# A change to a kernel

A Trainium2 kernel in raw Bass. Each change is traced through the code before it is run; then its result is given, and at the end why.

## The inputs

From the reference program:

~~~python
D_MODEL = 1024
BATCH = 1
SEQ = 1024
DEPTH = 1
MIX_WIDTH = D_MODEL
ATTN_HEAD_DIM = 64
ATTN_WIDTH = MIX_WIDTH // 2
ATTN_HEADS = ATTN_WIDTH // ATTN_HEAD_DIM
ATTN_KV_HEADS = ATTN_HEADS // 4
ATTN_KV_WIDTH = ATTN_KV_HEADS * ATTN_HEAD_DIM
WINDOW = 128
ATTN_BLOCK = 128
HGRN_KEY_DIM = 128
HGRN_WIDTH = MIX_WIDTH - ATTN_WIDTH
HGRN_HEADS = HGRN_WIDTH // HGRN_KEY_DIM
HGRN_VAL_DIM = HGRN_WIDTH // HGRN_HEADS
HGRN_KEY_WIDTH = HGRN_HEADS * HGRN_KEY_DIM
CHUNK = 64
IN_SPLITS = (ATTN_WIDTH, ATTN_KV_WIDTH, ATTN_KV_WIDTH, HGRN_KEY_WIDTH, HGRN_KEY_WIDTH, HGRN_WIDTH, HGRN_WIDTH)
IN_COLS = sum(IN_SPLITS)
IN_OFFSETS = tuple(int(s) for s in np.cumsum(IN_SPLITS)[:-1])
D_FF = ((8 * D_MODEL) // 3 + 255) // 256 * 256
CONV_WIDTH = 3
N_MOD = 6
EPS = 1e-6
POOL_WIDTH = D_MODEL // 2
POOL_WINDOWS = (2, 4, 8, 16)
N_POOL_GROUPS = len(POOL_WINDOWS)
POOL_GROUP_DIM = POOL_WIDTH // N_POOL_GROUPS
DIFF_HEAD_DIM = 64
N_DIFF_HEADS = D_MODEL // (4 * DIFF_HEAD_DIM)
def setup_inputs(seed=0):
    out = dict(first_inputs(seed))
    for name, value in second_inputs(seed + 1).items():
        if name != "x":
            out[name + "_2"] = value
    return out
def setup_inputs(seed=0):
    import zlib
    import numpy as np
    out = dict(_drawn_inputs(seed))
    spreads = {}
    factors = {'mix_norm_g': 3.098,
     'attn_sinks': 64.0,
     'attn_out_g': 9.968,
     'hgrn_lb_logits': 6.619,
     'hgrn_out_g': 5.482,
     'ffn_norm_g': 3.048,
     'conv_b': 8.0,
     'lam_q1_2': 5.934,
     'lam_k1_2': 5.034,
     'lam_q2_2': 64.0,
     'lam_k2_2': 64.0}
    for name, (base, spread) in spreads.items():
        noise = np.random.default_rng([zlib.crc32(name.encode()), seed]).standard_normal(out[name].shape)
        drawn = base * np.exp(spread * noise) if base else spread * noise
        out[name] = jnp.asarray(drawn.astype(out[name].dtype))
    for name, factor in factors.items():
        out[name] = (out[name] * factor).astype(out[name].dtype)
    return out
~~~

## The kernel

This version passes the check below. Parts that the changes do not touch are left out, as marked.

~~~python
import numpy as np
import concourse.bass as bass
from concourse import mybir
from concourse.alu_op_type import AluOpType as ALU
F32 = mybir.dt.float32
F32R = mybir.dt.float32r
U32 = mybir.dt.uint32
ACT = mybir.ActivationFunctionType
AX = mybir.AxisListType
P = 128
D = 1024
T = 1024
KD = D // P
NB = T // P
# ... lines 15 to 19 left out
HEADS = 4
DH = 64
WINDOWS = (2, 4, 8, 16)
LEVELS = 7
NEG = -1e30
FAR = 1e32
F_TINY = 2.0 ** -63
SLOPE_STEP = 2.0 ** (-8.0 / HEADS)
LAMBDA_INIT = 0.2
T_F, T_Q, T_I, T_G, T_QA, T_KA, T_VA = 0, 4, 8, 12, 16, 20, 21
IN_TILES = 22
T_LN = 22
ATTN_UNITS = 6
M_SHIFT, M_SCALE, M_GATE, M_SHIFT_F, M_SCALE_F, M_GATE_F = (8 * n for n in range(6))
ADA_CHUNK = 512
# ... lines 35 to 40 stand in the diff
for _name, _width in (("c", 8), ("ada_b", 48), ("mix_g", 8), ("b_in", 22), ("attn_g", 4), ("lb0", 4), ("lb1", 4),
                      ("hgrn_g", 4), ("ffn_g", 8), ("cw0", FT), ("cw1", FT), ("cw2", FT), ("cb", FT), ("final_g", 8),
                      ("pool_scale", 4), ("subln", 1), ("pre_g", 8), ("post_g", 8), ("fpre_g", 8), ("fpost_g", 8)):
    COLS[_name] = (_n, _width)
    _n += _width
NCOLS = _n
C_IDENT, C_AMASK, C_LMASK, C_DIST = 0, 128, 384, 384 + LEVELS * 64
C_CNT = C_DIST + T
NCONST = C_CNT + 4 * 16
U_IN, U_OUT = 0, IN_TILES
U_FFN1 = U_OUT + KD
U_POOL = U_FFN1 + 6 * FG
U_Q = U_POOL + 4
U_BR_A = U_Q + 4
U_KV = U_BR_A + 4
# ... lines 56 to 61 left out
def build(nc, wstream, x_t, ada, cols_d, const_d, sinks_d, lams_d, pool_mix, x_spill, out, upto=99):
# ... lines 63 to 80 left out
    eps = small("eps", 1)
# ... lines 82 to 91 left out
    rms = small("rms", 8)
    rinv = small("rinv", 8)
    ms3 = small("ms3", 8)
# ... lines 95 to 122 left out
    ada_first = at("ada_first", [P, ADA_FIRST, KD, ADA_CHUNK], F32, A0)
# ... lines 124 to 133 left out
    def xk(name, shape, dtype, kib):
        return at(name, shape, dtype, XW0 + int(kib * K))
    ada_rest = xk("ada_rest", [P, KD, ADA_CHUNK], F32, 4 * T_G)
    at_p = [xk(f"at_p{j}", [P, T], F32, 88 + 4 * j) for j in range(2)]
    at_pt_s = [xk("at_pt0", [P, T], F32, 96), xw[:, T_VA, :]]
    va_tok = xk("va_tok", [P, NB, P], F32, 100)
    at_qs = xk("at_qs", [P, HALF], F32, 104)
    at_ks = xk("at_ks", [P, 256], F32, 106)
    ada_acc4 = wk("ada_acc4", [P, ADA_FIRST, ADA_CHUNK], F32, 4)
    sq = [wk(f"sq{s}", [P, T], F32, 64 + 4 * s) for s in range(2)]
    sq_sum = wk("sq_sum", [P, T], F32, 0)
    sg = [wk(f"sg{s}", [P, T], F32, 4 + 4 * s) for s in range(2)]
    sg_sum = wk("sg_sum", [P, T], F32, 12)
    y_acc = wk("y_acc", [P, KD, T], F32, 4)
    conv_u = wk("conv_u", [P, T], F32, 32)
    silu_u = wk("silu_u", [P, T], F32, 36)
# ... lines 150 to 160 stand in the diff
    gate_b = xk("gate_b", [P, KD, T], F32, 48)
    df_kv = xk("df_kv", [P, HEADS, 2, T], F32, 52)
    df_e = [xk(f"df_e{c}", [P, T], F32, 84 + 4 * c) for c in range(2)]
    df_at = xk("df_at", [P, NB, P], F32, 92)
    df_k = xk("df_k", [P, T], F32, 96)
    gate_t = [xk(f"gate_t{s}", [P, HALF], F32, 100 + 2 * s) for s in range(2)]
    df_q = xk("df_q", [P, 2, P], F32, 104)
    vt = xk("vt", [P, 4, T], F32, 84)
    do_hi = xk("do_hi", [P, 4, T], F32R, 80)
    do_lo = xk("do_lo", [P, 4, T], F32R, 0)
    y2 = xk("y2", [P, KD, T], F32, 48)
    post_t = [wk(f"post_t{s}", [P, T], F32, 8 + 4 * s) for s in range(2)]
    mix_t = [wk(f"mix_t{s}", [P, T], F32, 64 + 4 * s) for s in range(2)]
    ps = [nc.alloc_psum_tensor(f"ps{s}", [P, T], F32) for s in range(4)]
    ident = const[:, C_IDENT:C_IDENT + P]
# ... lines 176 to 183 left out
    def sem(name):
        return nc.alloc_semaphore(name)
# ... lines 186 to 205 left out
    ada_first_ready = [sem(f"ada_first_ready{j}") for j in range(ADA_FIRST)]
    cond_ready, ones_ready, eps_ready = sem("cond_ready"), sem("ones_ready"), sem("eps_ready")
    ada_first_acc, ada_first_sum, mod_first = sem("ada_first_acc"), sem("ada_first_sum"), sem("mod_first")
    ada_rest_ready, ada_rest_acc, ada_rest_sum, mod_rest = (sem("ada_rest_ready"), sem("ada_rest_acc"),
                                                            sem("ada_rest_sum"), sem("mod_rest"))
    sq_ready, sq_added, stat_ready, rms_ready, rinv_ready, rb_ready = (
        sem("sq_ready"), sem("sq_added"), sem("stat_ready"), sem("rms_ready"), sem("rinv_ready"), sem("rb_ready"))
# ... lines 213 to 217 left out
        sem(n) for n in ("hg_k", "hg_b", "hg_d", "hg_qe", "hg_e", "hg_qem", "hg_kem", "hg_p"))
    hg_vs, hg_vt, hg_v, hg_kt, hg_ktok, hg_kv, hg_ss, hg_s, hg_cp, hg_dg, hg_dc, hg_o, hg_sq = (
        sem(n) for n in ("hg_vs", "hg_vt", "hg_v", "hg_kt", "hg_ktok", "hg_kv", "hg_ss", "hg_s", "hg_cp", "hg_dg",
                         "hg_dc", "hg_o", "hg_sq"))
# ... lines 222 to 224 left out
        sem(n) for n in ("at_q", "at_s", "at_m", "at_e", "at_t", "at_pt", "at_o", "at_done"))
    at_sq, at_on, at_ot = sem("at_sq"), sem("at_on"), sem("at_ot")
    mixed_hi, mixed_ready = sem("mixed_hi"), sem("mixed_ready")
    x_back = sem("x_back")
    out_free = sem("out_free")
    ffn = [{n: sem(f"ffn{b}_{n}") for n in ("conv0", "conv", "silu", "act", "hi", "act_ready", "dn_full",
                                            "dn_free")} for b in (1, 2)]
    fin_x, fin_ms, sg_ready, sg_added = sem("fin_x"), sem("fin_ms"), sem("sg_ready"), sem("sg_added")
    spilled = sem("spilled")
    pl_free, pl_w, pl_pooled, pl_mixed, pl_hi, pl_ready = (
        sem(n) for n in ("pl_free", "pl_w", "pl_pooled", "pl_mixed", "pl_hi", "pl_ready"))
    ba_full, ba_free = sem("ba_full"), sem("ba_free")
    gate_full, gate_tanh, gate_used = sem("gate_full"), sem("gate_tanh"), sem("gate_used")
    q_free, kv_free = sem("q_free"), sem("kv_free")
    vd_t, vd_ready, df_qs, df_s, df_m, df_ex, df_a, df_t, df_atr, df_pv, df_oc = (
        sem(n) for n in ("vd_t", "vd_ready", "df_qs", "df_s", "df_m", "df_ex", "df_a", "df_t", "df_atr",
                         "df_pv", "df_oc"))
# ... lines 242 to 249 stand in the diff
    fin_out, stored = sem("fin_out"), sem("stored")
    dve_chain, act_chain, pool_chain = sem("dve_chain"), sem("act_chain"), sem("pool_chain")
    block_cm = nc.Block()
    block = block_cm.__enter__()
    @block.sync
    def _(sp):
        def load_unit(u, s, first=False):
            if not first:
                sp.wait_ge(w_split, 2 * u - 2)
            sp.dma_start(raw[s][:, :], wstream[u, :, :]).then_inc(raw_ready[s], 16)
        def load_ada(j, first=False):
            if not first:
                sp.wait_ge(ada_rest_sum, j)
            sp.dma_start(ada_rest[:, :, :], ada[ADA_FIRST + j, :, :, :]).then_inc(ada_rest_ready, 16)
        sp.dma_start(cols[:, :], cols_d).then_inc(cols_ready, 16)
        for j in range(2):
# ... lines 266 to 273 stand in the diff
                load_unit(2 * i + s, s)
            load_ada(i)
        with sp.Fori(ADA_REST, UPTO.get(upto, UNITS) // 2) as i:
            for s in range(2):
                load_unit(2 * i + s, s)
    @block.gpsimd
    def _(pool):
        pool.memset(ones[:, :], 1.0).then_inc(ones_ready, 1)
        pool.memset(eps[:, :], EPS).then_inc(eps_ready, 1)
        def add_squares(src, total, ready, added, count):
            for k in range(KD):
                pool.wait_ge(ready, count + k + 1)
                if k == 0:
                    pool.tensor_copy(total[:, :], src[0][:, :]).then_inc(added, 1)
                else:
                    pool.wait_ge(added, count + k)
                    pool.tensor_tensor(total[:, :], total[:, :], src[k % 2][:, :], ALU.add).then_inc(added, 1)
        add_squares(sq, sq_sum, sq_ready, sq_added, 0)
        pool.wait_ge(ones_ready, 1)
        def split(u, s, i, first=False):
# ... lines 294 to 320 left out
        if upto < 3:
            return
        pool.wait_ge(hg_inv, 2)
        for g in range(HEADS):
            o_g = xw[:, T_QA + g, :].rearrange("p (n f) -> p n f", n=NB)
            pool.tensor_tensor(o_g, o_g, at_rinv[:, :].rearrange("p (n a) -> p n a", a=1).broadcast_to([P, NB, P]),
                               ALU.mult).then_inc(at_on, 1)
        def splits(first, end):
            with pool.Fori(first // 2, min(end, UPTO.get(upto, UNITS)) // 2) as i:
                for s in range(2):
                    split(2 * i + s, s, i)
        splits(IN_TILES + 2, U_POOL)
        if upto < 5:
            return
        add_squares(sg, sg_sum, sg_ready, sg_added, 0)
# ... lines 336 to 343 stand in the diff
            for k in range(nk):
                wsl = slice(off + k * P, off + (k + 1) * P)
                a, z = start and k == 0, stop and k == nk - 1
                for h in range(2):
                    sl = slice(h * HALF, (h + 1) * HALF)
                    pe.matmul(ps_out[:, sl], w_hi[s][:, wsl], hi[:, first_k + k, sl], start=a, stop=False)
                    pe.matmul(ps_out[:, sl], w_hi[s][:, wsl], lo[:, first_k + k, sl], start=False, stop=False)
                for h in range(2):
                    sl = slice(h * HALF, (h + 1) * HALF)
                    mm = pe.matmul(ps_out[:, sl], w_lo[s][:, wsl], hi[:, first_k + k, sl], start=False, stop=z)
            return mm
        def gemm_pair(i, u0, hi, lo, free):
            for s in range(2):
                pe.wait_ge(w_split, 2 * (2 * i + (u0 + s)) + 2)
                pe.wait_ge(free, 2 * i + (s + 1))
# ... lines 359 to 381 left out
        def gemm(units, u0, hi, lo, free, first=0):
            with pe.Fori(first, units // 2) as i:
                gemm_pair(i, u0, hi, lo, free)
        def branch(u0, hi, lo, full, free):
            with pe.Fori(0, 2) as i:
                for s in range(2):
                    pe.wait_ge(w_split, 2 * (2 * i + (u0 + s)) + 2)
                    for n in range(2):
                        pe.wait_ge(free, 4 * i + (2 * s + n + 1))
                        unit_tile(ps[n], s, 4, n * 4 * P, hi, lo).then_inc(unit_done if n else full, 1)
        def token_sums(dst, src):
            for j in range(NB):
                mm = pe.matmul(dst[:, j:j + 1], src[:, j * P:(j + 1) * P], ones[:, :], start=True, stop=True)
            return mm
        def spread(dst, src):
            for j in range(NB):
                mm = pe.matmul(dst[:, j * P:(j + 1) * P], src[:, j:j + 1].broadcast_to([P, P]), ident,
# ... lines 399 to 405 stand in the diff
        def transposes(dst, src, n=NB):
            for j in range(n):
                mm = pe.transpose(dst[:, j * P:(j + 1) * P], src[:, j * P:(j + 1) * P], ident)
            return mm
# ... lines 410 to 417 stand in the diff
        def ada_chunk(j):
            pe.wait_ge(ada_rest_acc, j + 1)
            for n in range(4):
                mm = pe.matmul(ps[3][:, HALF + n:HALF + n + 1], ada_rest[:, 0, n * P:(n + 1) * P], ones[:, :],
                               start=True, stop=True)
            mm.then_inc(ada_rest_sum, 1)
        pe.wait_ge(mod_first, 1)
        first_pair(U_IN, h_hi, h_lo, h_ready, 0)
        ada_chunk(0)
        with pe.Fori(1, ATTN_UNITS // 2) as i:
            gemm_pair(i, U_IN, h_hi, h_lo, in_free)
            ada_chunk(i)
        pe.wait_ge(in_free, 2 + 1)
        transposes(ps[2], xw[:, T_VA, :]).then_inc(va_t, 1)
        def fill(n, f):
# ... lines 433 to 437 left out
        def window(n, first=False, with_ada=False):
# ... lines 439 to 483 left out
        window(0, first=True, with_ada=True)
# ... lines 485 to 489 left out
        if upto < 2:
# ... lines 491 to 536 left out
        if upto < 3:
# ... lines 538 to 551 left out
        gemm(KD, U_OUT, h_hi, h_lo, out_free, first=1)
        norm(1)
        if upto < 5:
            return
        def ffn_phase(f, u0, hready):
# ... lines 557 to 564 left out
                        pe.wait_ge(w_split, 2 * unit + 2 * s + 2)
                    if n >= 2:
                        pe.wait_ge(f["dn_free"], 8 * i + (n - 9))
                    unit_tile(ps[2 + n % 2], s, 2, (n % 4) * 2 * P, act_hi, act_lo).then_inc(
                        unit_done if n % 4 == 3 else f["dn_full"], 1)
            first_pair(u0, h_hi, h_lo, h_ready, hready)
            for k in range(2):
                up(1, k, u0 + 2 + k)
            with pe.Fori(1, FG) as i:
                pe.wait_ge(f["act"], 2 * i - 1)
                for k in range(2):
                    up(0, k, 6 * i + (u0 + k - 2))
                down(i, 6 * i + u0)
                for k in range(2):
                    pe.wait_ge(f["dn_free"], 8 * i + (k - 1))
# ... lines 580 to 586 stand in the diff
        pe.wait_ge(rinv_ready, 4)
        spread(ps[2], rinv3).then_inc(rb_ready, 1)
        spread(ps[3], rinv).then_inc(rb_ready, 1)
        if upto < 6:
            return
        first_pair(U_POOL, h_hi, h_lo, h_ready, 2 * KD)
        gemm(4, U_POOL, h_hi, h_lo, pl_free, first=1)
        gemm(4, U_Q, h_hi, h_lo, q_free)
        pe.wait_ge(pl_w, 16)
        for g in range(4):
            pe.wait_ge(pl_pooled, g + 1)
            pe.wait_ge(pl_ready, g - 1) if g >= 2 else None
            for h in range(2):
                mm = pe.matmul(half(ps[2 + g % 2], h), pool_w[:, g, :], half(pool_d[:, g, :], h), start=True,
                               stop=True)
# ... lines 602 to 604 left out
        if upto < 7:
# ... lines 606 to 641 left out
                if i:
                    pe.wait_ge(df_oc, NB * h + i)
                for kc in range(i + 1):
                    mm = pe.matmul(ps[3][:, 0:P], df_at[:, kc, :], df_kv[:, h, 1, kc * P:(kc + 1) * P],
                                   start=(kc == 0), stop=(kc == i))
                mm.then_inc(df_pv, 1)
                if i + 1 < NB:
                    gate_half(h, i + 1)
        for h in range(HEADS):
            pe.wait_ge(df_on, h + 1)
            transposes(ps[h], qo[:, h, :]).then_inc(df_ot, 1)
        if upto < 8:
            return
        pe.wait_ge(do_ready, 4)
        branch(U_BR_B, do_hi, do_lo, bb_full, bb_free)
# ... lines 657 to 663 stand in the diff
        norm(6)
    @block.scalar
    def _(act):
        chain = Chain(act, act_chain)
        def root_table():
            act.wait_ge(eps_ready, 1)
            act.activation(warm[:, :], eps[:, :], ACT.Sqrt)
        def squares(n, src, ready, gain=None):
            root_table()
# ... lines 673 to 679 stand in the diff
                        act.wait_ge(sg_added, k - 1)
                    act.activation(sg[k % 2][:, :], src[:, k, :], ACT.Square, scale=gain(k)).then_inc(sg_ready, 1)
        def norm(n, src, ready, gain=None):
            squares(n, src, ready, gain)
            act.wait_ge(stat_ready, n + 1)
            act.activation(rms[:, :], ps[3][:, 0:NB], ACT.Sqrt, bias=eps[:, :], scale=1.0 / D).then_inc(rms_ready, 1)
        def norm_split(m, shift=None):
            for k in range(KD):
                act.wait_ge(nrm_scaled, KD * m + k + 1)
                act.activation(h_hi[:, k, :], sq[k % 2][:, :], ACT.Identity,
                               bias=(mod[:, shift + k:shift + k + 1] if shift is not None else 0.0)).then_inc(nrm_hi, 1)
        act.dma_start(const[:, :], const_d).then_inc(const_ready, 16)
        act.dma_start(sinks[:, :], sinks_d.partition_broadcast(P)).then_inc(sinks_loaded, 16)
        act.dma_start(lams[:, :], lams_d.partition_broadcast(P)).then_inc(lam_loaded, 16)
        act.wait_ge(cols_ready, 16)
        act.activation(cond[:, :], col("c", 0, 8), ACT.Silu).then_inc(cond_ready, 1)
        act.wait_ge(eps_ready, 1)
        norm(0, x, lambda k: act.wait_ge(x_ready[k // 4], 16))
# ... lines 698 to 703 left out
        for s, t in enumerate((T_VA, T_KA)):
            act.wait_ge(unit_done, U_IN + s + 1)
            act.activation(xw[:, t, :], ps[s][:, :], ACT.Identity, bias=col("b_in", t)).then_inc(in_free, 1)
        with act.Fori(1, ATTN_UNITS // 2) as i:
            for s in range(2):
                act.wait_ge(unit_done, 2 * i + (U_IN + s + 1))
                act.wait_ge(cols_ready, 16)
                act.activation(xw[:, 2 * i + (T_QA + s - 2), :], ps[s][:, :], ACT.Identity,
                               bias=colv("b_in")[:, 2 * i + (T_QA + s - 2), :]).then_inc(in_free, 1)
# ... lines 713 to 715 left out
        def window(n, first=False):
            lo = P if first else 0
            def exps(j):
                act.wait_ge(at_m, 2 * n + (j + 1))
                for g in range(HEADS):
                    part = at_p[j][:, g * 256 + lo:(g + 1) * 256]
                    act.activation(part, part, ACT.Exp, bias=at_neg[:, 4 * j + g:4 * j + g + 1],
# ... lines 723 to 727 left out
            def filled(f):
# ... lines 729 to 734 left out
                act.activation(xw[:, 2 * n + s, hf * HALF:(hf + 1) * HALF], half(ps[3], 1), ACT.Identity,
                               bias=colv("b_in")[:, 2 * n + s, :]).then_inc(fill_used, 1)
# ... lines 737 to 744 left out
        window(0, first=True)
# ... lines 746 to 751 left out
        for h in range(HEADS):
            act.activation(xw[:, T_F + h, :], xw[:, T_F + h, :], ACT.Identity, scale=one_minus_lb[:, h:h + 1],
                           bias=lb[:, h:h + 1]).then_inc(hg_act, 1)
        with act.Fori(ADA_BLOCKS, NB) as n:
            window(n)
        if upto < 2:
# ... lines 758 to 765 left out
        def finish(h):
# ... lines 767 to 769 left out
            for c in range(NB):
                sl = slice(c * P, (c + 1) * P)
                ins = act.activation(hb[:, 14, sl], ps[2][:, sl], ACT.Square, accum_out=hg_part[:, c:c + 1])
# ... lines 773 to 777 left out
        def head(h, first=False):
# ... lines 779 to 799 left out
        head(0, first=True)
        for n in range(NB):
            ins = act.activation(half(xw[:, T_KA + n // 2 % 2, :], n % 2).rearrange("p (g f) -> p g f", g=HEADS),
                                 o_blocks[:, n, :, :], ACT.Square, accum_out=at_ssq[:, n:n + 1])
# ... lines 804 to 811 left out
        if upto < 3:
# ... lines 813 to 816 left out
        act.activation(hg_rms[:, :], hg_ssq[:, :], ACT.Sqrt, bias=eps[:, :], scale=1.0 / P).then_inc(hg_root, 1)
        act.activation(at_rms[:, :], at_ssq[:, :], ACT.Sqrt, bias=eps[:, :], scale=1.0 / (4 * P)).then_inc(hg_root, 1)
        for h in range(HEADS):
# ... lines 820 to 822 left out
            act.activation(h_hi[:, 2 * h + 1, :], ps[2 + h % 2][:, :], ACT.Copy, scale=col("attn_g", h)).then_inc(mixed_hi, 1)
        if upto < 4:
            return
        norm(1, x, lambda k: act.wait_ge(out_free, 2 + k + 1))
        norm_split(1, M_SHIFT_F)
        if upto < 5:
            return
        def ffn_phase(f, conv, u0):
            def tile(i, t, tail=False):
                act.wait_ge(unit_done, u0 + 2 * t + 1 if tail else 6 * i + (u0 + 4 * t - 1))
                if conv:
                    act.wait_ge(cols_ready, 16)
                    act.activation(conv_u[:, :], ps[2 * t][:, :], ACT.Identity, scale=colv("cw2")[:, 2 * i + t, :],
                                   bias=colv("cb")[:, 2 * i + t, :]).then_inc(f["conv0"], 1)
# ... lines 837 to 845 left out
                tile(0, t, tail=True)
            with act.Fori(1, FG) as i:
                for t in range(2):
                    tile(i, t)
        ffn_phase(ffn[0], True, U_FFN1)
        norm(2, x, lambda k: act.wait_ge(ffn[0]["dn_free"], 8 * (FG - 1) + k + 1), gain=lambda k: col("final_g", k))
        act.wait_ge(fin_ms, 1)
        act.activation(rms3[:, :], ms3[:, :], ACT.Sqrt, bias=eps[:, :], scale=1.0 / D).then_inc(rms_ready, 1)
        norm_split(2)
        if upto < 6:
            return
        act.wait_ge(fin_x, KD)
        act.dma_start(x_spill, x).then_inc(spilled, 16)
        act.dma_start(pool_w[:, :, :], pool_mix).then_inc(pl_w, 16)
        act.sem_inc(pl_free, 2)
# ... lines 861 to 867 stand in the diff
        with act.Fori(0, 2) as i:
            for s in range(2):
                act.wait_ge(unit_done, 2 * i + (U_Q + s + 1))
                act.wait_ge(spilled, 16)
                act.activation(qo[:, 2 * i + s, :], ps[s][:, :], ACT.Copy, scale=DH ** -0.5).then_inc(q_free, 1)
        for g in range(4):
            act.wait_ge(pl_mixed, g + 1)
            act.activation(br_hi[:, g, :], ps[2 + g % 2][:, :], ACT.Copy, scale=col("pool_scale", g)).then_inc(pl_hi, 1)
        act.wait_ge(q_free, 2 + 4)
        act.sem_inc(ba_free, 2)
        with act.Fori(0, KD // 2) as i:
            for s in range(2):
                if s:
                    act.wait_ge(unit_done, i + (U_BR_A + 1))
                else:
                    act.wait_ge(ba_full, i + 1)
                act.wait_ge(spilled, 16)
                act.activation(gated[:, 2 * i + s, :], ps[s][:, :], ACT.Copy, scale=0.5).then_inc(ba_free, 1)
        if upto < 7:
# ... lines 887 to 901 left out
        with act.Fori(0, HEADS) as h:
            act.activation(df_k[:, :], df_kv[:, h, 0, :], ACT.Copy)
            act.activation(df_q[:, 0, :], qo[:, h, 0:P], ACT.Copy).then_inc(df_qs, 1)
            for i in range(NB):
                nk = (i + 1) * P
                act.wait_ge(df_m, NB * h + (i + 1))
                for c in range(2):
                    ins = act.activation(df_e[c][:, 0:nk], df_e[c][:, 0:nk], ACT.Exp, bias=df_neg[:, c:c + 1],
# ... lines 910 to 918 left out
                act.activation(gate_t[i % 2][:, :], half(ps[3], 1), ACT.Tanh, scale=0.5).then_inc(gate_tanh, 1)
# ... lines 920 to 923 left out
        for h in range(2, HEADS):
            for i in range(NB):
                sl = slice(i * P, (i + 1) * P)
                ins = act.activation(vt[:, h, sl], qo[:, h, sl], ACT.Square, accum_out=df_ssq[:, NB * h + i:NB * h + i + 1])
        ins.then_inc(df_sq, 1)
        act.wait_ge(df_sq, 2)
        act.activation(df_rms[:, :], df_ssq[:, :], ACT.Sqrt, bias=eps[:, :], scale=1.0 / P).then_inc(df_root, 1)
        if upto < 8:
            return
        act.wait_ge(lam_exp, 2)
        for h in range(HEADS):
            act.wait_ge(df_ot, h + 1)
            act.activation(do_hi[:, h, :], ps[h][:, :], ACT.Copy, scale=subln8[:, :]).then_inc(do_hi_ready, 1)
        for n in range(KD):
            act.wait_ge(bb_free, 2 + n + 1)
            act.activation(h_hi[:, n, :], gated[:, n, :], ACT.Copy).then_inc(mx_hi, 1)
        act.wait_ge(mx_ready, KD)
        act.dma_start(x, x_spill).then_inc(x_back2, 16)
        act.sem_inc(o2_free, 2)
        def out2_tile(k):
            act.wait_ge(unit_done, U_OUT2 + k + 1)
# ... lines 945 to 958 stand in the diff
    def _(dve):
        chain = Chain(dve, dve_chain)
        def add_square(n, k):
            m = KD * SQ_RUN[n]
            dve.wait_ge(sq_ready, m + k + 1)
# ... lines 964 to 970 stand in the diff
                add_square(n, k)
            dve.wait_ge(rms_ready, n + 1)
            dve.reciprocal(rinv[:, :], rms[:, :]).then_inc(rinv_ready, 1)
            dve.wait_ge(rb_ready, n + 1)
        def norm_split(m, src, gain, shift=None):
            def low(k):
                dve.wait_ge(nrm_hi, KD * m + k + 1)
                if shift is None:
                    ins = dve.tensor_tensor(h_lo[:, k, :], sq[k % 2][:, :], h_hi[:, k, :].bitcast(F32), ALU.subtract)
                else:
                    ins = dve.scalar_tensor_tensor(h_lo[:, k, :], sq[k % 2][:, :], mod[:, shift + k:shift + k + 1],
                                                   h_hi[:, k, :].bitcast(F32), ALU.add, ALU.subtract)
                ins.then_inc(h_ready, 1)
            for k in range(KD):
                if k >= 2:
                    low(k - 2)
                    dve.wait_ge(h_ready, KD * m + k - 1)
                dve.scalar_tensor_tensor(sq[k % 2][:, :], src[:, k, :], gain(k), ps[2][:, :], ALU.mult,
# ... lines 989 to 991 left out
        def ada_sum(dst, src, inc=None):
            w = ADA_CHUNK // 2
            for k in range(KD):
                for hh in range(2):
                    sl = slice(hh * w, (hh + 1) * w)
                    if k == 0:
                        ins = dve.tensor_scalar(dst[:, sl], src[:, k, sl], cond[:, 0:1], None, ALU.mult)
                    else:
                        chain.wait(1)
                        ins = dve.scalar_tensor_tensor(dst[:, sl], src[:, k, sl], cond[:, k:k + 1], dst[:, sl],
                                                       ALU.mult, ALU.add)
                    if inc is not None and k == KD - 1 and hh == 1:
                        ins.then_inc(inc, 1)
                    else:
                        chain.step(ins)
        dve.wait_ge(cols_ready, 16)
# ... lines 1008 to 1014 stand in the diff
        chain.step(dve.tensor_tensor(mod[:, 0:16], ps[3][:, 16:32], col("ada_b", 0, 16), ALU.add))
        chain.wait()
        dve.scalar_tensor_tensor(gain_m[:, :], mod[:, M_SCALE:M_SCALE + 8], 1.0, col("mix_g", 0, 8), ALU.add,
                                 ALU.mult).then_inc(mod_first, 1)
        dve.wait_ge(mod_first, 1)
        norm_split(0, x, lambda k: gain_m[:, k:k + 1], M_SHIFT)
        dve.wait_ge(lam_loaded, 16)
        chain.step(dve.tensor_tensor(one_minus_lb[:, :], col("lb0", 0, 4), col("lb1", 0, 4), ALU.subtract))
        chain.step(dve.tensor_tensor_reduce(lams[:, 0:64], lams[:, 0:64], lams[:, 64:128], 1.0, 0.0, ALU.mult,
                                            ALU.add, lam_s[:, 0:1]))
        dve.tensor_tensor_reduce(lams[:, 128:192], lams[:, 128:192], lams[:, 192:256], 1.0, 0.0, ALU.mult,
                                 ALU.add, lam_s[:, 1:2]).then_inc(lam_ready, 1)
        dve.wait_ge(lam_exp, 2)
        chain.step(dve.tensor_scalar(one_minus_lb[:, :], lb[:, :], -1.0, 1.0, ALU.mult, ALU.add))
        chain.step(dve.tensor_tensor(neg_lam[:, :], lam_s[:, 3:4], lam_s[:, 2:3], ALU.subtract))
        chain.step(dve.tensor_scalar(subln8[:, :], col("subln"), 1.0 - LAMBDA_INIT, None, ALU.mult))
        chain.wait()
        chain.step(dve.tensor_scalar(neg_lam[:, :], neg_lam[:, :], -LAMBDA_INIT, None, ALU.add))
# ... lines 1033 to 1035 left out
        def ada_products(j):
            dve.wait_ge(ada_rest_ready, 16 * j + 16)
            ada_sum(ada_rest[:, 0, :], ada_rest, ada_rest_acc)
        def ada_mod(j):
            dve.wait_ge(ada_rest_sum, j + 1)
            dve.tensor_tensor(mod_v[:, j, :], ps[3][:, HALF:HALF + 4], ada_b_v[:, j, :], ALU.add).then_inc(mod_rest, 1)
# ... lines 1042 to 1056 left out
        def window(n, first=False, with_ada=False):
# ... lines 1058 to 1063 left out
            for j in range(2):
                hd = slice(4 * j, 4 * j + 4)
                dve.wait_ge(at_s, 2 * n + (j + 1))
                chain.step(dve.tensor_tensor(p_v[j][:, :, lo:], ps[j][:, :].rearrange("p (g t) -> p g t", g=HEADS)[:, :, lo:],
                                             amask[:, :, lo:].broadcast_to([P, HEADS, w]), ALU.add))
                chain.wait()
                chain.step(dve.tensor_reduce(at_max[:, hd], p_v[j][:, :, lo:], AX.X, ALU.max))
# ... lines 1071 to 1077 left out
            for j in range(2):
                hd = slice(4 * j, 4 * j + 4)
                dve.wait_ge(at_e, 2 * n + (j + 1))
                chain.step(dve.tensor_tensor(at_sum[:, hd], at_sum[:, hd], at_es[:, hd], ALU.add))
# ... lines 1082 to 1091 left out
        window(0, first=True, with_ada=True)
# ... lines 1093 to 1097 left out
        dve.scalar_tensor_tensor(gain_f[:, :], mod[:, M_SCALE_F:M_SCALE_F + 8], 1.0, col("ffn_g", 0, 8), ALU.add,
# ... lines 1099 to 1103 left out
        if upto < 2:
# ... lines 1105 to 1136 left out
        def state_step(h, c):
# ... lines 1138 to 1142 left out
            ins = dve.scalar_tensor_tensor(state[:, (c + 1) * P:(c + 2) * P], state[:, c * P:(c + 1) * P],
                                           chunk_decay[:, c:c + 1], ps[2][:, c * P:(c + 1) * P], ALU.mult, ALU.add)
# ... lines 1145 to 1150 left out
        with dve.Fori(0, HEADS) as h:
            chain.enter(h, NB - 2)
            dve.tensor_scalar(k_f, xw[:, T_F + h, :], -1.0, 1.0, ALU.mult, ALU.add).then_inc(hg_k, 1)
            dve.wait_ge(g_ready, h + 1)
            dve.tensor_tensor_scan(b_c, resets, xw[:, T_LN + h, :], 0.0, ALU.mult, ALU.add).then_inc(hg_b, 1)
# ... lines 1156 to 1186 left out
        if upto < 3:
# ... lines 1188 to 1217 left out
        if upto < 4:
# ... lines 1219 to 1224 left out
        for n in range(KD):
            dve.wait_ge(unit_done, U_OUT + n + 1)
            dve.scalar_tensor_tensor(x[:, n, :], ps[n % 2][:, :], gate_m[:, n:n + 1], x[:, n, :],
                                     ALU.mult, ALU.add).then_inc(out_free, 1)
            if n:
                add_square(1, n - 1)
        norm(1)
        norm_split(1, x, lambda k: gain_f[:, k:k + 1], M_SHIFT_F)
        if upto < 5:
            return
        def ffn_phase(f, conv, u0, last_norm, residual):
            def product(i, t, first=False):
                u, v = ps[2 * t], ps[2 * t + 1]
                if conv:
                    dve.wait_ge(f["conv0"], 2 * i + (t + 1))
                    chain.step(dve.scalar_tensor_tensor(conv_u[:, 1:], u[:, 0:T - 1], colv("cw1")[:, 2 * i + t, :],
                                                        conv_u[:, 1:], ALU.mult, ALU.add))
                    chain.wait()
                    dve.scalar_tensor_tensor(conv_u[:, 2:], u[:, 0:T - 2], colv("cw0")[:, 2 * i + t, :],
                                             conv_u[:, 2:], ALU.mult, ALU.add).then_inc(f["conv"], 1)
# ... lines 1245 to 1275 left out
        ffn_phase(ffn[0], True, U_FFN1, 2,
                  lambda n, acc: dve.scalar_tensor_tensor(x[:, n, :], acc[:, :], gate_f[:, n:n + 1], x[:, n, :],
                                                          ALU.mult, ALU.add))
        add_square(2, KD - 1)
        chain.step(dve.tensor_tensor(gain_3[:, :], col("final_g", 0, 8), col("pre_g", 0, 8), ALU.mult))
        dve.wait_ge(rms_ready, 3)
        dve.reciprocal(rinv[:, :], rms[:, :]).then_inc(rinv_ready, 1)
        dve.wait_ge(rinv_ready, 3)
        chain.step(dve.tensor_tensor(ms3[:, :], rinv[:, :], rinv[:, :], ALU.mult))
        chain.wait()
        dve.tensor_tensor(ms3[:, :], ms3[:, :], ps[3][:, NB:2 * NB], ALU.mult).then_inc(fin_ms, 1)
        dve.wait_ge(rms_ready, 4)
        chain.step(dve.reciprocal(rinv3[:, :], rms3[:, :]))
        chain.wait()
        dve.tensor_tensor(rinv3[:, :], rinv3[:, :], rinv[:, :], ALU.mult).then_inc(rinv_ready, 1)
        dve.wait_ge(rb_ready, 3)
        norm_split(2, x, lambda k: gain_3[:, k:k + 1])
        dve.wait_ge(rb_ready, 4)
# ... lines 1294 to 1296 left out
        if upto < 6:
            return
        dve.wait_ge(pl_free, 2 + 4)
        for g, w in enumerate(WINDOWS):
            p = pool_p[:, g, :]
# ... lines 1302 to 1304 left out
            for r in range(g + 1):
# ... lines 1306 to 1309 left out
                chain.step(dve.tensor_tensor(dst[:, sh:], src[:, sh:], src[:, 0:T - sh], ALU.add))
# ... lines 1311 to 1315 left out
            dve.tensor_tensor(pool_d[:, g, 0:16], edge, p[:, 0:16], ALU.subtract)
            dve.scalar_tensor_tensor(pool_d[:, g, 16:], src[:, 16:], 1.0 / w, p[:, 16:], ALU.mult,
# ... lines 1318 to 1322 left out
        if upto < 7:
            return
        dve.wait_ge(vd_ready, 4)
        bias = const[:, C_DIST:C_DIST + T]
# ... lines 1327 to 1331 left out
        def diff_head(h, gate):
            for i in range(NB):
# ... lines 1334 to 1339 left out
                for c in range(2):
                    chain.step(dve.tensor_tensor_reduce(df_e[c][:, 0:nk], ps[c][:, 0:nk], bias[:, T - nk:T], 1.0,
                                                        -3e38, ALU.add, ALU.max, df_max[:, c:c + 1]))
# ... lines 1343 to 1354 left out
                dve.scalar_tensor_tensor(df_e[0][:, 0:nk], df_e[1][:, 0:nk], df_ratio[:, :], df_e[0][:, 0:nk],
                                         ALU.mult, ALU.add).then_inc(df_a, 1)
                dve.wait_ge(gate_tanh, NB * h + (i + 2))
                gate(4 * h + i // 2, i % 2, gate_t[i % 2]).then_inc(gate_used, 1)
            chain.step(dve.tensor_scalar(bias, bias, SLOPE_STEP, None, ALU.mult))
            diff_out(h, NB - 1)
            dve.wait_ge(df_oc, NB * h + NB)
        def gate_a(n, hf, t):
            sl = slice(hf * HALF, (hf + 1) * HALF)
            return dve.scalar_tensor_tensor(gated[:, n, sl], t[:, :], 1.0, gated[:, n, sl], ALU.add, ALU.mult)
        def gate_b_tile(n, hf, t):
            return dve.tensor_scalar(gate_b[:, n - KD, hf * HALF:(hf + 1) * HALF], t[:, :], 1.0, None, ALU.add)
        for first, gate in ((0, gate_a), (HEADS // 2, gate_b_tile)):
# ... lines 1368 to 1371 left out
        for h in range(2):
            for i in range(NB):
                sl = slice(i * P, (i + 1) * P)
                ins = dve.tensor_tensor_reduce(vt[:, h, sl], qo[:, h, sl], qo[:, h, sl], 1.0, 0.0, ALU.mult, ALU.add,
# ... lines 1376 to 1384 left out
        if upto < 8:
# ... lines 1386 to 1390 left out
        dve.sem_inc(bb_free, 2)
        def mixed_low(n):
            dve.wait_ge(mx_hi, n + 1)
            dve.tensor_tensor(h_lo[:, n, :], gated[:, n, :], h_hi[:, n, :].bitcast(F32),
                              ALU.subtract).then_inc(mx_ready, 1)
        for n in range(KD):
            if n % 2:
                dve.wait_ge(unit_done, U_BR_B + n // 2 + 1)
            else:
                dve.wait_ge(bb_full, n // 2 + 1)
            chain.step(dve.scalar_tensor_tensor(mix_t[n % 2][:, :], ps[n % 2][:, :], 0.5, gate_b[:, n, :], ALU.mult,
                                                ALU.mult))
            chain.wait()
            dve.tensor_tensor(gated[:, n, :], gated[:, n, :], mix_t[n % 2][:, :], ALU.add).then_inc(bb_free, 1)
            if n:
# ... lines 1406 to 1425 stand in the diff
            return
        dve.memset(y_acc[:, :, :], 0.0).then_inc(y_zero, 1)
        dve.wait_ge(y_zero, 1)
        ffn_phase(ffn[1], False, U_FFN2, 6,
                  lambda n, acc: dve.tensor_tensor(y_acc[:, n, :], y_acc[:, n, :], acc[:, :], ALU.add))
        norm(6)
        post(1, y_acc, "fpost_g", sq)
    block_cm.__exit__(None, None, None)
def constants():
    t = np.zeros((P, NCONST), np.float32)
    r = np.arange(P)
    t[:, C_IDENT:C_IDENT + P] = np.eye(P)
    rel = P + r[:, None] - np.arange(2 * P)[None, :]
    t[:, C_AMASK:C_AMASK + 2 * P] = np.where((rel >= 0) & (rel < P), 0.0, NEG)
    for lv in range(LEVELS):
# ... lines 1441 to 1454 left out
def branch_units(w):
    u = up_units(w)
    return u.reshape(KD // 2, 2, P, HALF).transpose(0, 2, 1, 3).reshape(KD // 2, P, D)
def ffn_units(first, second, down):
    a, b = up_units(first), up_units(second)
    d = down.reshape(FG, 2, P, 2, 4, P).transpose(0, 3, 2, 4, 1, 5).reshape(FT, P, D)
# ... lines 1461 to 1464 left out
def kernel(**inputs):
# ... lines 1466 to 1468 left out
    heads = np.arange(D // 2).reshape(2, HEADS, DH).transpose(1, 0, 2).reshape(-1)
# ... lines 1470 to 1483 left out
    assert wstream.shape == (UNITS, P, D)
# ... lines 1485 to 1491 left out
    arrays = {
        "wstream": wstream,
        "x_t": v["x"][0].T.reshape(KD, P, T).transpose(1, 0, 2),
        "ada": v["ada_w"][0].reshape(KD, P, ADA_FIRST + ADA_REST, ADA_CHUNK).transpose(2, 1, 0, 3),
# ... lines 1496 to 1510 left out
    return np.ascontiguousarray(y.transpose(1, 0, 2).reshape(D, T).T).reshape(1, T, D)
~~~

## The check

Each version is built for the chip and then run in the instruction-level simulator with its race detector on. The run must end, and the outputs must be finite and agree with the reference within bounds. A version can fail by a data race, a semaphore race, a deadlock, NaN or inf, wrong values, a read of memory that it has not written, or a refusal by the build. The simulator fills memory that was never written with NaN and refuses most reads of bytes that still belong to an earlier tile.

## Change 1, to the kernel above

~~~diff
--- before.py
+++ after.py
@@ -35,6 +35,7 @@
 ADA_FIRST = 4
 ADA_REST = 8
 SQ_RUN = {0: 0, 1: 1, 2: 2, 4: 3, 5: 4, 6: 5}
+ADD_RUN = {0: 0, 1: 1, 2: 2, 4: 3, 6: 4}
 ADA_BLOCKS = ADA_REST - 3
 COLS = {}
 _n = 0
@@ -150,11 +151,11 @@
     act_f = wk("act_f", [P, T], F32, 40)
     act_hi = wk("act_hi", [P, 2, T], F32R, 44)
     act_lo = wk("act_lo", [P, 2, T], F32R, 52)
-    pool_p = xk("pool_p", [P, 4, T], F32, 16)
     gated = xk("gated", [P, KD, T], F32, 16)
     br_hi = xk("br_hi", [P, 4, T], F32R, 48)
     br_lo = xk("br_lo", [P, 4, T], F32R, 64)
-    pool_d = xk("pool_d", [P, 4, T], F32, 80)
+    pool_d = xk("pool_d", [P, 4, T], F32, 32)
+    pool_p = xk("pool_p", [P, 4, T], F32, 80)
     pool_s = [xk(f"pool_s{s}", [P, T], F32, 96 + 4 * s) for s in range(2)]
     pool_w = xk("pool_w", [P, 4, P], F32, 104)
     qo = xk("qo", [P, 4, T], F32, 0)
@@ -242,8 +243,8 @@
     df_sq, df_root, df_on, df_ot = (sem(n) for n in ("df_sq", "df_root", "df_on", "df_ot"))
     do_hi_ready, do_ready = sem("do_hi_ready"), sem("do_ready")
     bb_full, bb_free, mx_hi, mx_ready = (sem(n) for n in ("bb_full", "bb_free", "mx_hi", "mx_ready"))
-    o2_free, x_back2, post_scaled, post_added = (
-        sem(n) for n in ("o2_free", "x_back2", "post_scaled", "post_added"))
+    o2_free, x_back2, post_scaled, post_even, post_odd, tile_sums = (
+        sem(n) for n in ("o2_free", "x_back2", "post_scaled", "post_even", "post_odd", "tile_sums"))
     lam_ready, lam_exp = sem("lam_ready"), sem("lam_exp")
     lam_loaded, sinks_loaded = sem("lam_loaded"), sem("sinks_loaded")
     y_zero = sem("y_zero")
@@ -266,8 +267,8 @@
             sp.dma_start(x[:, 4 * j:4 * j + 4, :], x_t[:, 4 * j:4 * j + 4, :]).then_inc(x_ready[j], 16)
         for j in range(ADA_FIRST):
             sp.dma_start(ada_first[:, j, :, :], ada[j, :, :, :]).then_inc(ada_first_ready[j], 16)
-            if j % 2:
-                load_unit(j // 2, j // 2, first=True)
+            if j >= ADA_FIRST - 2:
+                load_unit(j - 2, j - 2, first=True)
         load_ada(0, first=True)
         with sp.Fori(1, ADA_REST) as i:
             for s in range(2):
@@ -336,8 +337,15 @@
         splits(U_POOL, U_FFN2 + 2)
         if upto < 8:
             return
-        add_squares(sq, sq_sum, sq_ready, sq_added, KD * SQ_RUN[5])
+        pool.wait_ge(x_back2, 16)
+        def post_odd_tiles(m, tmp):
+            for k in range(1, KD, 2):
+                pool.wait_ge(post_scaled, KD * m + k + 1)
+                pool.tensor_tensor(x[:, k, :], x[:, k, :], tmp[k % 2][:, :], ALU.add).then_inc(post_odd, 1)
+        post_odd_tiles(0, post_t)
         splits(U_FFN2 + 2, UNITS)
+        if upto >= 9:
+            post_odd_tiles(1, sq)
     @block.tensor
     def _(pe):
         def unit_tile(ps_out, s, nk, off, hi, lo, first_k=0, start=True, stop=True):
@@ -399,7 +407,7 @@
                                start=True, stop=True)
             return mm
         def norm(n):
-            pe.wait_ge(sq_added, KD * (SQ_RUN[n] + 1))
+            pe.wait_ge(sq_added, KD * (ADD_RUN[n] + 1))
             token_sums(ps[3], sq_sum).then_inc(stat_ready, 1)
             pe.wait_ge(rinv_ready, n + 1)
             spread(ps[2], rinv).then_inc(rb_ready, 1)
@@ -410,8 +418,9 @@
         pe.wait_ge(ones_ready, 1)
         pe.wait_ge(const_ready, 16)
         norm(0)
-        pe.wait_ge(ada_first_acc, 1)
         for j in range(16):
+            if j % 4 == 0:
+                pe.wait_ge(ada_first_acc, j // 4 + 1)
             mm = pe.matmul(ps[3][:, 16 + j:17 + j], ada_acc4[:, j // 4, (j % 4) * P:(j % 4 + 1) * P], ones[:, :],
                            start=True, stop=True)
         mm.then_inc(ada_first_sum, 1)
@@ -580,7 +589,7 @@
                     up(1, k, 6 * i + (u0 + 2 + k))
             down(FG, u0 + 6 * FG - 2)
         ffn_phase(ffn[0], U_FFN1, KD)
-        pe.wait_ge(sq_added, KD * (SQ_RUN[2] + 1))
+        pe.wait_ge(sq_added, KD * (ADD_RUN[2] + 1))
         token_sums(ps[3], sq_sum)
         pe.wait_ge(sg_added, KD)
         token_sums(ps[3][:, NB:], sg_sum).then_inc(stat_ready, 2)
@@ -657,7 +666,11 @@
         first_pair(U_OUT2, h_hi, h_lo, mx_ready, 0, dst=(ps[2], ps[3]))
         gemm(KD, U_OUT2, h_hi, h_lo, o2_free, first=1)
         norm(4)
-        norm(5)
+        for k in range(KD):
+            pe.wait_ge(sq_ready, KD * SQ_RUN[5] + k + 1)
+            token_sums(ps[3][:, NB * (k + 1):], sq[k % 2]).then_inc(tile_sums, 1)
+        pe.wait_ge(rinv_ready, 6)
+        spread(ps[2], rinv).then_inc(rb_ready, 1)
         if upto < 9:
             return
         ffn_phase(ffn[1], U_FFN2, 3 * KD)
@@ -673,7 +686,7 @@
             for k in range(KD):
                 ready(k)
                 if k >= 2:
-                    act.wait_ge(sq_added, KD * SQ_RUN[n] + k - 1)
+                    act.wait_ge(sq_added, KD * ADD_RUN[n] + k - 1)
                 act.activation(sq[k % 2][:, :], src[:, k, :], ACT.Square).then_inc(sq_ready, 1)
                 if gain is not None:
                     if k >= 2:
@@ -861,7 +874,7 @@
         with act.Fori(0, 2) as i:
             for s in range(2):
                 act.wait_ge(unit_done, 2 * i + (U_POOL + s + 1))
-                act.wait_ge(spilled, 16)
+                act.wait_ge(eps_ready, 1)
                 act.activation(pool_p[:, 2 * i + s, :], ps[s][:, :], ACT.Copy).then_inc(pl_free, 1)
         act.wait_ge(pl_free, 2 + 4)
         act.sem_inc(q_free, 2)
@@ -945,14 +958,21 @@
             act.activation(y2[:, k, :], ps[k % 2 if k >= 2 else 2 + k][:, :], ACT.Copy).then_inc(o2_free, 1)
             act.wait_ge(o2_free, 2 + k + 1)
         norm(4, y2, out2_tile)
-        norm(5, x, lambda k: act.wait_ge(post_added, k + 1))
+        root_table()
+        for k in range(KD):
+            act.wait_ge(post_odd if k % 2 else post_even, k // 2 + 1)
+            if k >= 2:
+                act.wait_ge(tile_sums, k - 1)
+            act.activation(sq[k % 2][:, :], x[:, k, :], ACT.Square).then_inc(sq_ready, 1)
+        act.wait_ge(stat_ready, 6)
+        act.activation(rms[:, :], ms3[:, :], ACT.Sqrt, bias=eps[:, :], scale=1.0 / D).then_inc(rms_ready, 1)
         norm_split(3)
         if upto < 9:
             return
         ffn_phase(ffn[1], False, U_FFN2)
         norm(6, y_acc, lambda k: act.wait_ge(ffn[1]["dn_free"], 8 * (FG - 1) + k + 1))
         for k in range(KD):
-            act.wait_ge(post_added, KD + k + 1)
+            act.wait_ge(post_odd if k % 2 else post_even, KD // 2 + k // 2 + 1)
             act.dma_start(out[:, k, :], x[:, k, :]).then_inc(stored, 16)
         act.wait_ge(stored, 16 * KD)
     @block.vector
@@ -964,7 +984,7 @@
             if k == 0:
                 dve.tensor_copy(sq_sum[:, :], sq[0][:, :]).then_inc(sq_added, 1)
             else:
-                dve.wait_ge(sq_added, m + k)
+                dve.wait_ge(sq_added, KD * ADD_RUN[n] + k)
                 dve.tensor_tensor(sq_sum[:, :], sq_sum[:, :], sq[k % 2][:, :], ALU.add).then_inc(sq_added, 1)
         def norm(n, added=KD - 1):
             for k in range(added, KD):
@@ -1008,7 +1028,7 @@
         dve.wait_ge(cond_ready, 1)
         for j in range(ADA_FIRST):
             dve.wait_ge(ada_first_ready[j], 16)
-            ada_sum(ada_acc4[:, j, :], ada_first[:, j, :, :], ada_first_acc if j == ADA_FIRST - 1 else None)
+            ada_sum(ada_acc4[:, j, :], ada_first[:, j, :, :], ada_first_acc)
             if j == ADA_FIRST - 2:
                 norm(0, added=KD)
         dve.wait_ge(ada_first_sum, 1)
@@ -1406,20 +1426,22 @@
                 mixed_low(n - 1)
         mixed_low(KD - 1)
         def post(m, y, gain, tmp):
+            def add(k):
+                dve.wait_ge(post_scaled, KD * m + k + 1)
+                dve.tensor_tensor(x[:, k, :], x[:, k, :], tmp[k % 2][:, :], ALU.add).then_inc(post_even, 1)
             for k in range(KD):
                 if k >= 2:
-                    dve.wait_ge(post_added, KD * m + k - 1)
+                    dve.wait_ge(post_odd if k % 2 else post_even, KD // 2 * m + k // 2)
                 dve.scalar_tensor_tensor(tmp[k % 2][:, :], y[:, k, :], col(gain, k), ps[2][:, :], ALU.mult,
                                          ALU.mult).then_inc(post_scaled, 1)
-                if k:
-                    dve.wait_ge(post_scaled, KD * m + k)
-                    dve.tensor_tensor(x[:, k - 1, :], x[:, k - 1, :], tmp[(k - 1) % 2][:, :],
-                                      ALU.add).then_inc(post_added, 1)
-            dve.wait_ge(post_scaled, KD * m + KD)
-            dve.tensor_tensor(x[:, KD - 1, :], x[:, KD - 1, :], tmp[(KD - 1) % 2][:, :], ALU.add).then_inc(post_added, 1)
+                if k % 2:
+                    add(k - 1)
         norm(4, added=0)
         dve.wait_ge(x_back2, 16)
         post(0, y2, "post_g", post_t)
+        dve.wait_ge(tile_sums, KD)
+        dve.tensor_reduce(ms3[:, :], ps[3][:, NB:NB * (KD + 1)].rearrange("p (k j) -> p j k", k=KD), AX.X,
+                          ALU.add).then_inc(stat_ready, 1)
         norm(5, added=KD)
         norm_split(3, x, lambda k: col("fpre_g", k))
         if upto < 9:
~~~

### Trace

1. The hunks in order.
   - `ADD_RUN` is a second run table for `sq_added`, without run 5.
   - `pool_d` moves from 80 to 32 KiB of the xk region, and `pool_p` from 16 to 80.
   - `post_added` gives way to `post_even`, `post_odd` and `tile_sums`.
   - SP loads weight units 0 and 1 after ada chunks 2 and 3.
   - Pool drops its run-5 `add_squares`, waits `x_back2`, and adds odd tiles of x in both posts.
   - PE waits `ada_first_acc` per chunk. Run 5 becomes per-tile `token_sums` into ps[3] columns 8 to 71.
   - ACT waits `eps_ready` instead of `spilled` before `pool_p`, and has new run-5 squares and new output waits.
   - DVE increments `ada_first_acc` every chunk, adds even tiles, and reduces ps[3] into `ms3`.

2. SP: j=2 calls `load_unit(0, 0)` and j=3 calls `load_unit(1, 1)`. These are the same units and slots, each without a wait as before, so only the time changes.

3. Ada chunks. `ada_sum` puts the increment on k=7, hh=1; the hh=0 op is stepped just before it on the same queue. PE at j=0, 4, 8, 12 waits 1, 2, 3, 4 and reads `ada_acc4[:, j // 4, ...]`, the chunk just finished. Does dropping a chain step break `chain.wait(1)`? The next chunk's k=0 pair is stepped, and k=1 depends only on that pair. `ada_products` already uses the same form repeatedly with an increment.

4. Can PE now write ps[3] columns 16 to 31 while another engine is in that bank? ACT reads ps[3][:, 0:8] for run 0. PE's `norm(0)` waits `rinv_ready` 1, which follows `rms_ready` 1, so that read is over. DVE reads columns 16:32 only after `ada_first_sum`. DVE's `norm(0, added=KD)` at j=2 waits `rb_ready` 1, which PE raises before it waits for any chunk, so there is no cycle.

5. The pool buffers, 16 KiB each. `pool_p` now covers 80 to 96 and `pool_s` starts at 96, so they abut. `br_lo` ends at 80. `pool_d` covers 32 to 48 and overlaps `gated` tiles 4 to 7. Could a `gated` write hit `pool_d` while PE reads it? ACT passes `act.wait_ge(pl_mixed, g + 1)` up to 4 before its first `gated` write, and PE's matmuls complete in program order.

   Later users of 80 to 96 are `df_kv`'s end, `vt`, `df_e` and `do_hi`. They belong to a phase after `pl_mixed` 4, and PE reached that count only through `pl_pooled` 4, which follows DVE's reads of `pool_p`.

6. Is dropping `spilled` before `pool_p` safe? x is 32 KiB, and its address line is left out. `qo` at 0 to 16 and `gated` at 16 to 48 keep the `spilled` wait; `br_hi` at 48 has none. That suggests x sits low in this region, clear of 80 to 96. If x were at 16 to 48, DVE's `pool_d` writes would race with the spill DMA, because DVE has no `spilled` wait. At 0 to 32 nothing overlaps. No printed line fixes the address. `qo`'s guard at 0 to 16 fits the second layout, so no fault can be shown. Of the earlier tenants of 80 to 96, tiles 20, 21 and `at_p` belong to attention work that precedes `fin_x`.

7. Post, m=0. DVE does STT 0 and STT 1 (`post_scaled` 2), then add(0) waits 1 and raises `post_even` 1. Pool k=1 waits 2 and raises `post_odd` 1. For k=2 DVE waits `post_even` 1, so `tmp[0]` is free; for k=3 it waits `post_odd` 1, so `tmp[1]` is free. For k=7 it waits `post_odd` 3, which is tile 5. Pool's last wait is 8. With m=1 the DVE waits are 4 + k//2 and Pool's 8 + k + 1, consistent with totals 4 and 4 from the first post. Each semaphore has one producer. Pool handles fp32 SBUF operands only, and waits for `x_back2` itself.

8. Does Pool's new blocking starve PE of weights? The splits up to `U_FFN2 + 2` come before it, covering OUT2 and the first FFN2 pair. The removed `add_squares` blocked at the same place. The second call comes after the last split.

9. Run 5 squares. ACT tile k waits `post_even` or `post_odd` at k//2 + 1; tile 7 waits `post_odd` 4. For k≥2 it waits `tile_sums` k-1, so PE has read tile k-2 from that slot. `sq_ready` stood at 32 after runs 0, 1, 2 and 4; PE waits 33 to 40. Tile 0's overwrite of `sq[0]` follows run 4's adds, which `stat_ready` 5 already covers.

10. PE writes columns 8(k+1)+j: 8 to 15 first, 64 to 71 last, all inside one 512-column bank. Each matmul is its own start/stop. The Trainium skill says `first_mm` clears the bits, not the data, so earlier sums survive. ACT's run-4 read of columns 0:8 ended before `rinv_ready` 5. DVE's reduce waits `tile_sums` 8, and meanwhile its post reads ps[2], another bank. The view of columns 8 to 72 as (k j) → j k is [P, 8, 8]; reduced over k it gives `ms3` [P, 8], and one PSUM input is legal. The sum equals the old total up to rounding.

11. Counts: `stat_ready` is 5 after run 4, 6 from DVE's reduce, and 7 from PE in run 6, with the producers ordered through rms, rinv and rb. `rms_ready`, `rinv_ready` and `rb_ready` reach 6. DVE's `norm(5, added=KD)` has an empty add loop, so `ADD_RUN[5]` is never looked up. Run 6: `sq_ready` base 40, `sq_added` base 32. ACT k=2 waits 33, the copy of tile 0; the last add waits 39. PE waits 8·5=40, which matches.

12. Does the memset of `y_acc` (4 to 36) hit `post_t` (8 to 16) while Pool reads it? DVE waited `tile_sums` 8, which needs the square of tile 7, hence `post_odd` 4. The same wait frees both `sq` slots before `norm_split(3)`. In the second post, Pool's x writes follow DVE's `post_scaled`, which is later than `norm_split(3)`. Output DMAs wait 4 + k//2 + 1 on the right parity, the last being 8.

13. The semaphore total grows by two, and the full list is not printed. The riskiest new access is `pool_d` at 32 to 48. Its `gated` overlap is closed by `act.wait_ge(pl_mixed, g + 1)`, and its relation to x rests on an unprinted address. All counts and orders traced agree, so the forecast is a pass, with a data race at x as the residual risk.

Verdict before the run: it passes the check (chance of passing: 85 in 100).

### Result

The version passed the check.

## Why change 1 passed

A near version deadlocked:

~~~text
DeadlockException: Deadlock detected!
simulate(): machine quiescent with 47 timeline(s) still parked — deadlock:
  core 0 I-4799: parked on SemWait { wait: SyncWait { sync_type: semaphore, id: 196, ant_name: Some("ffn2_dn_free"), wait_mode: sem_ge_imm, wait_value: Some(84), wait_reg: None }, receive_overhead_ns: 29 }
  core 0 I-4817: parked on De
~~~

From that version to this one (the hunks that bear on the fault; 2 others are left out):

~~~diff
--- before.py
+++ after.py
@@ -36,4 +36,5 @@
 ADA_REST = 8
 SQ_RUN = {0: 0, 1: 1, 2: 2, 4: 3, 5: 4, 6: 5}
+ADD_RUN = {0: 0, 1: 1, 2: 2, 4: 3, 6: 4}
 ADA_BLOCKS = ADA_REST - 3
 COLS = {}
@@ -407,5 +408,5 @@
             return mm
         def norm(n):
-            pe.wait_ge(sq_added, KD * (SQ_RUN[n] + 1))
+            pe.wait_ge(sq_added, KD * (ADD_RUN[n] + 1))
             token_sums(ps[3], sq_sum).then_inc(stat_ready, 1)
             pe.wait_ge(rinv_ready, n + 1)
@@ -686,5 +687,5 @@
                 ready(k)
                 if k >= 2:
-                    act.wait_ge(sq_added, KD * SQ_RUN[n] + k - 1)
+                    act.wait_ge(sq_added, KD * ADD_RUN[n] + k - 1)
                 act.activation(sq[k % 2][:, :], src[:, k, :], ACT.Square).then_inc(sq_ready, 1)
                 if gain is not None:
@@ -964,5 +965,5 @@
                 act.wait_ge(tile_sums, k - 1)
             act.activation(sq[k % 2][:, :], x[:, k, :], ACT.Square).then_inc(sq_ready, 1)
-        act.wait_ge(sums_ready, 1)
+        act.wait_ge(stat_ready, 6)
         act.activation(rms[:, :], ms3[:, :], ACT.Sqrt, bias=eps[:, :], scale=1.0 / D).then_inc(rms_ready, 1)
         norm_split(3)
@@ -984,5 +985,5 @@
                 dve.tensor_copy(sq_sum[:, :], sq[0][:, :]).then_inc(sq_added, 1)
             else:
-                dve.wait_ge(sq_added, m + k)
+                dve.wait_ge(sq_added, KD * ADD_RUN[n] + k)
                 dve.tensor_tensor(sq_sum[:, :], sq_sum[:, :], sq[k % 2][:, :], ALU.add).then_inc(sq_added, 1)
         def norm(n, added=KD - 1):
@@ -1441,5 +1442,5 @@
         dve.wait_ge(tile_sums, KD)
         dve.tensor_reduce(ms3[:, :], ps[3][:, NB:NB * (KD + 1)].rearrange("p (k j) -> p j k", k=KD), AX.X,
-                          ALU.add).then_inc(sums_ready, 1)
+                          ALU.add).then_inc(stat_ready, 1)
         norm(5, added=KD)
         norm_split(3, x, lambda k: col("fpre_g", k))
~~~

The riskiest part is the counting, because run 5 no longer increments `sq_added`, while run 6 still does. After runs 0, 1, 2 and 4 it stands at 32. With `ADD_RUN` giving 6 the value 4, DVE's copy of tile 0 makes 33, its add of tile 1 waits 33, ACT's tile 2 waits 33, and PE waits 40, which the add of tile 7 supplies.

The near version used `SQ_RUN[6]`, which is 5. DVE's add of tile 1 waited for 41 while the count could only be 33. The message names `ffn2_dn_free` at 84. With FG = 11 this is likely PE in `down`, n = 5: 8·11 + (5 − 9) = 84, so 83 had been given. That fits DVE parking in `add_square(6, 1)` after residual 2; DVE's residual loop is left out. ACT at tile 3 also waits 84, but it would first park at tile 2 on 41.

A second shortfall is repaired too. ACT's `norm(6)` waits `stat_ready` 7. With `sums_ready` the total was 6; the reduce's increment of `stat_ready` makes 7 (not run alone).

The rule, from the code, is that a wait's threshold must be reachable from the increments left.

On a chip. No chip run of this version is shown, and a pass in the simulator leaves that open.

The trace in hindsight. Step 11 decided it: it recounts `sq_added` with base 32 and `stat_ready` up to 7, the two counts that the near version left short.

No step's conclusion is shown false. Step 5's list of later users of 80 to 96 is incomplete: among others it leaves out `df_at`, at 92 to 96, which belongs to the same phase as `df_e`, so the ordering argument covers it. Step 6 is loose: "tiles 20, 21 and `at_p`" leaves out, among others, `xw[:, T_LN + h]` for h 0 and 1, at 88 to 96 KiB if xw starts the region. That is HGRN work, also before `fin_x`. Its "DVE has no `spilled` wait" holds of the printed lines, since some DVE lines there are left out. Step 6 rests on x's unprinted address, step 3 on the unprinted `Chain`. The pass settles for the simulator that the pool buffers' new places race with nothing it tracks.

To carry over. When a run stops incrementing a cumulative semaphore, recompute every later threshold on it, and on any semaphore that the run's replacement must still advance, separately from counters that keep their old numbering.
